# A change to a kernel

A Trainium2 kernel in raw Bass. Each change is traced through the code before it is run; then its result is given, and at the end why.

## The inputs

From the reference program:

~~~python
D_MODEL = 1024
BATCH = 1
SEQ = 512
DEPTH = 1
CHUNK = 64
SGU_BLOCK = 128
D_A = 1024
A_GROUPS = 8
A_GROUP_DIM = D_A // A_GROUPS
D_B = 1024
POOL_WINDOWS = (2, 4, 8, 16)
B_GROUPS = len(POOL_WINDOWS)
B_GROUP_DIM = D_B // B_GROUPS
D_C = 1024
CONV_WIDTH = 3
N_BRANCH = 3
SPLIT_SIZES = (D_A, D_A, D_A, D_B, D_B, D_C, D_C, D_C, D_C, N_BRANCH * D_MODEL)
N_IN = sum(SPLIT_SIZES)
SPLIT_OFFSETS = tuple(int(o) for o in np.cumsum(SPLIT_SIZES)[:-1])
RMS_EPS = 1e-6
LN_EPS = 1e-5
DEPTH_2 = 2
N_EVEN = (DEPTH_2 + 1) // 2
N_ODD = DEPTH_2 // 2
EPS = 1e-6
W_A = 1024
S5_GROUP = 16
S5_GROUPS = W_A // S5_GROUP
S5_STATE = 64
S5_DT_MIN = 1e-3
S5_DT_MAX = 1e-1
W_B = 1024
CONV_K = 31
EV_INNER = W_A + W_B
EV_IN = 2 * W_A + 3 * W_B
GLA_HEADS = 4
GLA_DV = 2048
GLA_DK = GLA_DV // 2
GLA_HK = GLA_DK // GLA_HEADS
GLA_HV = GLA_DV // GLA_HEADS
GLA_LOWRANK = 16
GLA_TAU = 16.0
GLA_CHUNK = 64
OD_IN = 2 * GLA_DK + 2 * GLA_DV + GLA_LOWRANK
_drawn_inputs = setup_inputs
def setup_inputs(seed=0):
    out = dict(first_inputs(seed))
    for name, value in second_inputs(seed + 1).items():
        if name != "x":
            out[name + "_2"] = value
    return out
def setup_inputs(seed=0):
    import zlib
    import numpy as np
    out = dict(_drawn_inputs(seed))
    spreads = {}
    factors = {'sgu_ln_g': 4.017,
     'sgu_ln_b': 8.0,
     'sgu_b': 3.22,
     'pool_b': 8.0,
     'conv_b': 8.0,
     's5_lambda_re_2': 200.0,
     's5_b_glu_2': 8.0,
     'conv_ln_b_2': 3.204,
     's5_lambda_im_2': 28.376,
     's5_log_dt_2': 30.528,
     's5_b_re_2': 38.88,
     's5_b_im_2': 39.656,
     's5_c_re_2': 39.024,
     's5_c_im_2': 38.84}
    for name, (base, spread) in spreads.items():
        noise = np.random.default_rng([zlib.crc32(name.encode()), seed]).standard_normal(out[name].shape)
        drawn = base * np.exp(spread * noise) if base else spread * noise
        out[name] = __import__('jax').numpy.asarray(drawn.astype(out[name].dtype))
    for name, factor in factors.items():
        out[name] = (out[name] * factor).astype(out[name].dtype)
    return out
~~~

## The kernel

This version passes the check below. Parts that the changes do not touch are left out, as marked.

~~~python
from contextlib import ExitStack
import numpy as np
import concourse.bass as bass
from concourse import mybir
F32 = mybir.dt.float32
F32R = mybir.dt.float32r
U32 = mybir.dt.uint32
ALU = mybir.AluOpType
ACT = mybir.ActivationFunctionType
P = 128
SEQ = 512
D = 1024
KT = D // P
TT = SEQ // P
NC = 512
# ... lines 16 to 20 left out
CONV_K = 31
CPAD = CONV_K - 1
# ... lines 23 to 48 left out
def _add(name, chunks=0, side=0, a=0, d=0, lo=None):
    JOBS.append((name, chunks, side, a, d, lo))
def _section(name, a=0, d=0, chunks=4):
    for u in range(2):
        _add(f"{name}.{u}", chunks, 0, a, d)
_add("params", side=1, a=5)
_add("h_t.0", side=4, lo=("h", 4))
_add("h_t.1", side=4, lo=("h", 8))
_section("a_v", a=4)
_add("c_t", side=1, a=8)
_section("a_u", a=4)
_section("a_z", a=4)
for _i in range(4):
    _add(f"w_t.{_i}", side=1, a=2, d=2)
_add("sgu_t", side=1, a=2)
_section("g0", a=4)
for _i in range(2):
    _add(f"k.{_i}", side=1, a=4)
for _i in range(2):
    _add(f"sgu.{_i}", side=1, d=4)
# ... lines 69 to 71 left out
for _i in range(2):
    _add(f"pool.{_i}", side=1, d=4)
# ... lines 74 to 82 left out
_add("u_t.0", side=4, lo=("h", 20))
_add("u_t.1", side=4, lo=("h", 24))
_add("b_vg.0", 4, 0, 4)
_add("b_vg.1", 4, 0, 4)
_section("a_in", a=4)
for _u in range(2):
    _add(f"s5_t.{_u}", side=1, a=4)
for _i in range(4):
    _add(f"s5_z.{_i}", side=1, a=4)
_add("b_vg.2", 4, 0, 4)
_add("b_vg.3", 4, 0, 4)
_section("a_z2", a=4)
_section("b_z2", a=4)
for _i in range(2):
    _add(f"s5_y.{_i}", side=4, a=4)
for _i in range(2):
# ... lines 99 to 109 stand in the diff
NAMES = [j[0] for j in JOBS]
def _sum(column, upto):
    return sum(j[column] for j in JOBS[:upto])
def chunks_before(name):
    return _sum(1, NAMES.index(name))
def used_after(name):
# ... lines 116 to 119 left out
def act_after(name, k=0):
    i = NAMES.index(name)
    return _sum(3, i) + (k if k else JOBS[i][3])
# ... lines 123 to 127 left out
PAIRED = {chunks_before(f"b_vg.{i}") + q for i in range(4) for q in range(4)}
def transfers(n, since=0):
    return sum(2 if m in PAIRED else 1 for m in range(n % RING, n + 1, RING) if m >= since)
SUM_FROM, SUM_TO = chunks_before("a_in.0"), chunks_before("ev_b.0")
# ... lines 132 to 142 left out
    before = 16 * transfers(N_STATIC - RING) + 32
# ... lines 144 to 149 left out
        self.eng, self.sem, self.n, self.base = eng, sem, 0, 0
# ... lines 151 to 156 left out
def three_branch_s5_gla_kernel(nc, a, out):
    ctx = ExitStack()
    with ctx:
        def sem(name):
            return ctx.enter_context(nc.semaphore(name))
# ... lines 162 to 175 left out
        WR = put("WR", "WR", [RING, 2, NC])
        WH = put("WH", "WH", [RING, 2, NC], F32R)
        WL = put("WL", "WL", [RING, 2, NC], F32R)
        HH = put("HH", "HH", [KT, SEQ], F32R)
        HL = put("HL", "HL", [KT, SEQ], F32R)
        YH = put("YH", "YH", [KT, SEQ], F32R)
        YL = put("YL", "YL", [KT, SEQ], F32R)
        ident = put("ident", "ident", [P])
        PRM = put("PRM", "PRM", [8 * N_VEC])
        TMP = put("TMP", "TMP", [2, NC])
        XN0 = put("XN0", "R1", [TT, D])
        V = put("V", "R1", [TT, D])
        CH = put("CH", "R1", [KT, PPAD + SEQ])
        U = put("U", "R2", [KT, SEQ])
        X = put("X", "R3", [TT, D])
        WIN = put("WIN", "R3", [3, PPAD + SEQ])
        M = put("M", "R4", [KT, SEQ])
        XN1 = put("XN1", "R4", [TT, D])
        G = put("G", "R5", [KT, SEQ])
# ... lines 195 to 221 left out
        STAT = put("STAT", "SMALL", [4, 4], skip=272)
        BNA = put("BNA", "SMALL", [4, 2], skip=336)
        EPS = put("EPS", "SMALL", [2], skip=368)
        BNS = put("BNS", "R6", [TT, 2, 6])
        CP = put("CP", "R1", [KT, CPAD + SEQ])
# ... lines 227 to 233 left out
        AZ = put("AZ", "R4", [KT, SEQ])
        BZ = put("BZ", "R5", [KT, SEQ])
        XN2 = put("XN2", "R5", [TT, D])
        MU = put("MU", "R6", [SEQ])
        RS = put("RS", "R6", [SEQ])
        ONES = put("ONES", "R6", [P], skip=2048)
        GLUV = put("GLUV", "R6", [2, NC], skip=4096)
        GATEV = put("GATEV", "R4", [2, NC])
        SQ = put("SQ", "R3", [KT, SEQ])
# ... lines 243 to 255 left out
        LWR = put("LWR", "R4", [KT, LOWRANK], skip=8192)
        LWH = put("LWH", "R4", [KT, P], F32R)
        LWL = put("LWL", "R4", [KT, P], F32R, skip=4096)
# ... lines 259 to 264 left out
        JUNK2 = put("JUNK2", "YL", [2, NC])
# ... lines 266 to 280 left out
        PS = ctx.enter_context(nc.psum_tensor("PS", [P, 8, NC], F32))
        def bank(name, m):
            return PS[:, 4 * (NAMES.index(name) % 2) + m, :]
# ... lines 284 to 290 left out
        banks_act, banks_dve, side_done = sem("banks_act"), sem("banks_dve"), sem("side_done")
        act_seq, dve_seq, pool_seq = sem("act_seq"), sem("dve_seq"), sem("pool_seq")
        h_hi, h_lo, y_hi, y_lo = sem("h_hi"), sem("h_lo"), sem("y_hi"), sem("y_lo")
# ... lines 294 to 307 left out
        pool_rep = sem("pool_rep")
        sgw_masked = sem("sgw_masked")
        tmp_free = sem("tmp_free")
        ya_ready, d_ready, yb_ready, pads = sem("ya_ready"), sem("d_ready"), sem("yb_ready"), sem("pads")
        cpads = sem("cpads")
        x1_done, xn1, sq1, std1, sq2, std2 = (sem(n) for n in (
# ... lines 314 to 321 stand in the diff
        gu_in = sem("gu_in")
        e_abs, g_scan, e_q, e_ke, e_d, dec_in, qd_done, kx_done, qx_done = (sem(n) for n in (
            "e_abs", "g_scan", "e_q", "e_ke", "e_d", "dec_in", "qd_done", "kx_done", "qx_done"))
        lr_out, g_out, kt_out, sc_out, d_out, o_out, ot_out = (sem(n) for n in (
            "lr_out", "g_out", "kt_out", "sc_out", "d_out", "o_out", "ot_out"))
        qk_copied, v_copied, r_copied, kt_copied = (sem(n) for n in (
# ... lines 328 to 335 left out
        def col(name, kt, n=1):
# ... lines 337 to 344 left out
        def correction(b, ri, q, slot):
            seg = S[:, :, FB * b:FB * b + FB, :].rearrange("p r g (s j) -> p r g s j", j=SEG_CH)
            shape = [P, FB, SEG - 1, SEG_CH - 1]
            return (FIX[:, slot], seg[:, ri, :, 1:SEG, 0:SEG_CH - 1],
                    TAB[:, q, FB * b:FB * b + FB, 0:SEG_CH - 1].unsqueeze(2).to_broadcast(shape),
                    seg[:, ri ^ q, :, 0:SEG - 1, SEG_CH - 1:SEG_CH].to_broadcast(shape),
                    ALU.subtract if (ri, q) == (0, 1) else ALU.add)
# ... lines 352 to 355 left out
        def _(sp):
# ... lines 357 to 359 left out
            rows = [("pool_b", 1), ("pool_scale", 1), ("conv_w", 3), ("conv_b", 1), ("norm_pre_2", 2), ("s5_b_glu_2", 1),
                    ("conv_b_2", 1), ("conv_ln_g_2", 1), ("conv_ln_b_2", 1), ("conv_b_pw_2", 1)]
            r0 = 8
            for name, n in rows:
# ... lines 364 to 389 left out
            def unit(name, src, col0, cols=NC):
                for q in range(4):
                    chunk(chunks_before(name) + q, src[q * 2 * P:(q + 1) * 2 * P, col0:col0 + cols])
            def vg_unit(i):
                unit(f"b_vg.{i}", ev_in, EV_IN["b_val"] + 256 * i, D + 256)
            def section(name, src, col0, rows=D):
                n0 = chunks_before(name + ".0")
                per = rows // (2 * P)
                if n0 < RING or summed(n0 + 4) or summed(n0 - 4):
                    for u in range(2):
                        if u and n0 < RING:
                            c_tables()
                        for q in range(per):
                            chunk(n0 + u * per + q, src[q * 2 * P:(q + 1) * 2 * P, col0 + u * NC:col0 + (u + 1) * NC])
                    return
                with sp.Fori(0, 2) as u:
                    for q in range(per):
                        slot = q % RING
                        sp.wait_ge(w_lo, u * per + (n0 + q - RING + 1))
                        sp.dma_start(WR[:, slot, :, :],
                                     src[q * 2 * P:(q + 1) * 2 * P, bass.ds(u * NC + col0, NC)]
                                     .rearrange("(k p) n -> p k n", p=P)).then_inc(w_loaded[slot], 16)
# ... lines 412 to 415 left out
            for m in (d_wt[:, 0], d_wt[:, 1], d_g[:, 0], d_g[:, 1], d_tm):
                for g in range(2):
                    rows, cols = slice(64 * g, 64 * g + 64), slice(64 - 64 * g, P - 64 * g)
                    sp.dma_start(m[rows, :, cols],
                                 TMP[rows, 0, 0:64].unsqueeze(1).to_broadcast([64, PAIRS, 64])).then_inc(zeros_out, 16)
# ... lines 421 to 425 left out
            sp.wait_ge(banks_act, act_after("w_t.3"))
# ... lines 427 to 432 left out
            sp.wait_ge(side_done, side_after("sgu.1"))
# ... lines 434 to 442 left out
            sp.wait_ge(side_done, side_after("pool.1"))
# ... lines 444 to 462 left out
            sp.wait_ge(side_done, side_after("s5_z.3"))
# ... lines 464 to 472 left out
            section("b_z2", ev_in, EV_IN["b_z2"])
            unit("glu.0", a["s5_w_glu_2"][0], 0)
            sp.wait_ge(weights_used, used_after("b_z2.1"))
            vt_in_half(1)
            t6_in_half(1)
# ... lines 478 to 488 stand in the diff
            od_in, od_out = a["od_w_in_2"][0], a["od_w_out_2"][0]
            def head_chunk(n, j, pieces):
                if summed(N_STATIC - 1) and n is N_STATIC and j < RING:
                    sp.wait_ge(w_neg, n + (j - RING + 1) - SUM_FROM)
                else:
                    sp.wait_ge(w_lo, n + (j - RING + 1))
# ... lines 495 to 507 left out
            def head(h, last):
# ... lines 509 to 517 left out
                for u in range(2):
                    for q in range(2):
                        head_chunk(n, out_at(last) + 2 * u + q,
                                   [(0, NC, od_out[bass.ds(h * HV + q * 2 * P, 2 * P), u * NC:(u + 1) * NC])])
# ... lines 522 to 531 left out
        def _(pool):
# ... lines 533 to 535 left out
            pool.memset(EPS[:, 0:1], RMS_EPS).then_inc(consts, 1)
            pool.memset(EPS[:, 1:2], LN_EPS).then_inc(consts, 1)
# ... lines 538 to 570 left out
            pool.wait_ge(banks_act, act_after("params"))
# ... lines 572 to 634 left out
            pool.wait_ge(banks_act, act_after("c_t"))
# ... lines 636 to 651 left out
            pool.wait_ge(side_done, side_after("w_t.3"))
# ... lines 653 to 655 left out
            pool.wait_ge(side_done, side_after("sgu.1"))
# ... lines 657 to 660 left out
            pool.memset(CP[:, :, 0:CPAD], 0.0).then_inc(cpads, 1)
# ... lines 662 to 669 left out
            while n < SEG_CH:
# ... lines 671 to 673 left out
                for i, (y0, y1, op) in enumerate(((by[0], by[1], ALU.subtract), (by[1], by[0], ALU.add))):
# ... lines 675 to 684 left out
            summands = {"a_in": ev_in[:, EV_IN["a_in"]:],
                        "a_z2": ev_in[:, EV_IN["a_z2"]:], "b_z2": ev_in[:, EV_IN["b_z2"]:], "glu": a["s5_w_glu_2"][0],
                        "ev_a": ev_out[0:D, :], "pw": a["conv_w_pw_2"][0]}
            def add_weights(job):
                name, u = job.split(".")
                for q in range(4):
                    n = chunks_before(job) + q
# ... lines 692 to 699 left out
                    pool.dma_start(WL[:, n % RING, :, :],
                                   summands[name][q * 2 * P:(q + 1) * 2 * P, int(u) * NC:int(u) * NC + NC]
                                   .rearrange("(k p) n -> p k n", p=P), accum_op=ALU.add).then_inc(w_summed[n % RING], 16)
            for job in UNITS:
                if summed(chunks_before(job)):
                    add_weights(job)
            pool.wait_ge(sq_used, KT)
            pool.wait_ge(z_norm, KT)
# ... lines 708 to 722 left out
        def _(act):
# ... lines 724 to 729 left out
            def split(count=4):
                for n in range(state["chunk"], min(state["chunk"] + count, N_STATIC)):
                    act.wait_ge(w_loaded[n % RING], 16 * transfers(n))
                    if n >= RING:
                        act.wait_ge(weights_used, n - RING + 1)
                    act.activation(WH[:, n % RING, :, :], WR[:, n % RING, :, :], ACT.Copy).then_inc(w_hi, 1)
                    if summed(n):
                        act.activation(WL[:, n % RING, :, :], WR[:, n % RING, :, :], ACT.Copy, scale=-1.0).then_inc(w_neg, 1)
                state["chunk"] = min(state["chunk"] + count, N_STATIC)
            def rms_tile(x, t, junk, sq, std):
# ... lines 740 to 747 stand in the diff
                    act.activation(HH[:, kt0 + m, :], bank(job, m), ACT.Copy, scale=col(vec, kt0 + m)).then_inc(h_hi, 1)
            def hsplit(n, j0, count, value):
                for j in range(j0, j0 + count):
                    act.wait_ge(w_loaded[j % RING], value)
                    act.wait_ge(weights_used, n + (j - RING + 1))
                    act.activation(WH[:, j % RING, :, :], WR[:, j % RING, :, :], ACT.Copy).then_inc(w_hi, 1)
            def evac(job, outs, func, waits=None, inc=banks_act, **kw):
                act.wait_ge(weights_used if job in UNITS else side_done,
# ... lines 756 to 764 left out
            def value_gate(i):
                evac(f"b_vg.{i}", [CP[:, 2 * i + m, CPAD:] for m in range(2)], ACT.Copy)
                via_tmp(f"b_vg.{i}", ACT.Sigmoid, GATEV, range(2, 4))
            def via_tmp(job, func, to=TMP, banks=range(4), **kw):
                act.wait_ge(weights_used, used_after(job))
                for m in banks:
# ... lines 771 to 773 left out
                    act.activation(to[:, state["hi"] % 2, :], bank(job, m), func, **extra).then_inc(banks_act, 1)
                    state["hi"] += 1
            def y_halves(ready, count, src, kts):
                for kt in kts:
                    act.wait_ge(ready, count(kt))
                    act.activation(YH[:, kt, :], src(kt), ACT.Copy).then_inc(y_hi, 1)
            act.wait_ge(consts, 2)
            load_sqrt()
# ... lines 782 to 784 left out
            act.wait_ge(side_done, side_after("params"))
            for i, n in enumerate((116, 128, 120)):
                act.activation(PRM[:, 128 * i:128 * i + n], bank("params", i)[:, 0:n], ACT.Copy).then_inc(banks_act, 1)
            act.activation(LS[:, 0:3, :].rearrange("p i r -> p (i r)"), bank("params", 3)[:, 0:96], ACT.Copy).then_inc(banks_act, 1)
            act.activation(DCOL[:, :], bank("params", 3)[:, 96:P], ACT.Copy).then_inc(banks_act, 1)
            act.wait_ge(banks_act, act_after("params"))
# ... lines 791 to 804 left out
            def v_free(m):
                act.wait_ge(side_done, side_after("h_t.1"))
            split()
            evac("a_v.0", [V[:, m, 0:NC] for m in range(4)], ACT.Gelu_apprx_tanh, waits=v_free)
            split()
            evac("a_v.1", [V[:, m, NC:D] for m in range(4)], ACT.Gelu_apprx_tanh)
            act.wait_ge(side_done, side_after("c_t"))
            for i, (lags, sign) in enumerate(((GRE, 1.0), (GNI, -1.0))):
                for m in range(2):
                    for g in range(2):
                        half = slice(64 * g, 64 * g + 64)
                        src = bank("c_t", 2 * (i ^ g) + m).rearrange("p (r g q) -> p r g q", g=2, q=S5_GROUP)
                        act.activation(lags[half, 16 * m:16 * m + 16, 0, :], src[half, :, g, :], ACT.Copy, scale=sign).then_inc(banks_act, 1)
# ... lines 818 to 822 left out
            act.activation(STAT[:, 2, :], BNA[:, :, 1], ACT.Sqrt, bias=EPS[:, 1:2]).then_inc(v_std, 1)
            split()
            act.wait_ge(zeros_out, 16 * 10)
            via_tmp("a_z.0", ACT.Silu)
            split()
            via_tmp("a_z.1", ACT.Silu)
            act.wait_ge(pool_t, 1)
            for i in range(4):
                act.wait_ge(side_done, side_after(f"w_t.{i}"))
                for ri in range(2):
                    act.activation(WTS[0:64, ri, 8 * i:8 * i + 8, :],
                                   bank(f"w_t.{i}", 2 * ri)[0:64, :].rearrange("p (r n) -> p r n", r=8),
                                   ACT.Copy).then_inc(banks_act, 1)
            for m in range(2):
                if not m:
                    act.wait_ge(side_done, side_after("sgu_t"))
                act.activation(SGWT[:, 4 * m:4 * m + 4, :], bank("sgu_t", m).rearrange("p (g i) -> p g i", g=4),
                               ACT.Copy).then_inc(banks_act, 1)
# ... lines 841 to 845 left out
            for i in range(2):
                act.wait_ge(side_done, side_after(f"k.{i}"))
                if i:
                    act.wait_ge(lagged, 1)
                for m in range(4):
                    half, r0 = slice(64 * (m % 2), 64 * (m % 2) + 64), 8 * (m // 2)
                    act.activation(KS[half, r0:r0 + 8, :, :], bank(f"k.{i}", m)[half, :].rearrange("p (r l q) -> p r l q", r=8, l=T4),
                                   ACT.Copy).then_inc(banks_act, 1)
# ... lines 854 to 893 left out
            via_tmp("c_z.0", ACT.Silu)
            y_halves(tmp_free, lambda kt: 8 + kt + 1, lambda kt: U[:, kt, :], range(4))
            split()
            via_tmp("c_z.1", ACT.Silu)
# ... lines 898 to 905 left out
            load_sqrt()
            act.wait_ge(h_lo, 16)
# ... lines 908 to 923 left out
            for u in range(2):
# ... lines 925 to 928 left out
                for j in range(T4):
                    act.activation(AS[:, u, :, j, :], bank(f"a_in.{u}", j).rearrange("p (g q) -> p g q", q=S5_GROUP),
                                   ACT.Copy).then_inc(banks_act, 1)
# ... lines 932 to 934 left out
            for i in range(4):
                act.wait_ge(side_done, side_after(f"s5_z.{i}"))
                for m in range(4):
                    r0 = 8 * i + 4 * (m % 2)
                    act.activation(S[:, m // 2, r0:r0 + 4, 1:NCH],
                                   bank(f"s5_z.{i}", m).rearrange("p (r c) -> p r c", c=NCH)[:, :, 0:NCH - 1],
                                   ACT.Copy).then_inc(banks_act, 1)
# ... lines 942 to 947 left out
            evac("a_z2.0", [chunked(AZ[:, m, :]) for m in range(4)], ACT.Silu)
            split()
            evac("a_z2.1", [chunked(AZ[:, 4 + m, :]) for m in range(4)], ACT.Silu)
            split()
            act.wait_ge(carried, 1)
            evac("b_z2.0", [BZ[:, m, :] for m in range(4)], ACT.Silu)
            split()
            for m in range(4):
                act.wait_ge(side_done, side_after("s5_y.0", m + 1))
                act.activation(BZ[:, 4 + m, :], bank("b_z2.1", m), ACT.Silu).then_inc(banks_act, 1)
            for i in range(2):
                for m in range(4):
                    act.wait_ge(side_done, side_after(f"s5_y.{i}", m + 1) if i else side_after("s5_y.0"))
                    kt = 4 * i + m
                    dst = YT[:, :, kt * P:(kt + 1) * P].rearrange("c t (x q) -> c x t q", q=S5_GROUP)
                    act.activation(dst, bank(f"s5_y.{i}", m).rearrange("p (x t q) -> p x t q", x=8, t=T4),
                                   ACT.Gelu_apprx_tanh).then_inc(banks_act, 1)
            for i in range(2):
                for m in range(4):
                    act.wait_ge(side_done, side_after(f"y_t.{i}", m + 1))
                    act.activation(YH[:, 4 * i + m, :], bank(f"y_t.{i}", m), ACT.Copy).then_inc(y_hi, 1)
            def ya_halves(kts):
                for kt in kts:
                    act.wait_ge(tmp_free, 24 + kt + 1)
# ... lines 972 to 990 stand in the diff
                    act.activation(CP[:, kt, CPAD:], CP[:, kt, CPAD:], ACT.Silu, scale=col("ln_g2", kt),
# ... lines 992 to 1002 stand in the diff
                if u:
                    split()
                for m in range(4):
                    kt = 4 * u + m
                    act.wait_ge(banks_dve, dve_after(f"pw.{u}", m + 1))
                    act.activation(HH[:, kt, :], BZ[:, kt, :], ACT.Copy).then_inc(h_hi, 1)
            split()
            load_sqrt()
            act.wait_ge(h_lo, 40)
# ... lines 1012 to 1029 left out
            act.activation(LR[0:LOWRANK, :], PS[0:LOWRANK, 0, :], ACT.Copy).then_inc(banks_act, 1)
# ... lines 1031 to 1037 left out
            def head(h, last):
# ... lines 1039 to 1047 left out
                for m in range(2):
                    seq.wait(m + 3)
                    act.activation(ET[:, m, :], ET[:, m, :], ACT.Ln, bias=1.0).then_inc(e_abs, 1)
# ... lines 1051 to 1063 left out
                seq.inc(act.activation(STAT[:, 2, 0:1], EPS[:, 0:1], ACT.Silu))
                hsplit(n, QK_AT, 3, loaded(h, QK_AT, last))
                act.wait_ge(weights_used, n + 8)
                for m in range(4):
                    act.activation(RR[:, m, :], B[m], ACT.Silu).then_inc(r_copied, 1)
# ... lines 1069 to 1073 left out
                seq.inc(act.activation(STAT[:, 2, 0:1], EPS[:, 0:1], ACT.Sqrt))
# ... lines 1075 to 1079 left out
                act.activation(STAT[:, 1, :], STAT[:, 0, :], ACT.Sqrt, scale=1.0 / HV, bias=EPS[:, 0:1]).then_inc(o_std, 1)
# ... lines 1081 to 1091 left out
            for t in range(TT):
                for u in range(2):
# ... lines 1094 to 1096 left out
                    if u == 0:
                        act.wait_ge(sq5, 3 * t + 1)
                        act.activation(STAT[:, 1, t:t + 1], STAT[:, 0, t:t + 1], ACT.Copy, scale=1.0 / D, bias=RMS_EPS).then_inc(sq5, 1)
                act.wait_ge(sq5, 3 * t + 3)
                act.activation(STAT[:, 0, t:t + 1], STAT[:, 2, t:t + 1], ACT.Sqrt, scale=1.0 / D,
                               bias=STAT[:, 1, t:t + 1]).then_inc(std5, 1)
        @block.vector
        def _(dve):
            seq = Order(dve, dve_seq)
            state = {"chunk": 0, "via": 0}
            def split(count=4):
                for n in range(state["chunk"], min(state["chunk"] + count, N_STATIC)):
                    if summed(n):
                        continue
                    s = n % RING
                    dve.wait_ge(w_hi, n + 1)
                    dve.tensor_tensor(WL[:, s, :, :], WR[:, s, :, :], WH[:, s, :, :].bitcast(F32),
                                      ALU.subtract).then_inc(w_lo, SUM_TO - SUM_FROM + 1 if n == SUM_TO else 1)
                state["chunk"] = min(state["chunk"] + count, N_STATIC)
            def done(job):
                dve.wait_ge(weights_used if job in UNITS else side_done,
                            used_after(job) if job in UNITS else side_after(job))
# ... lines 1119 to 1126 left out
            def turned(job, kt0, vec, version):
                for m in range(4):
                    kt = kt0 + m
                    dve.wait_ge(h_hi, 8 * version + kt + 1)
                    dve.scalar_tensor_tensor(HL[:, kt, :], bank(job, m), col(vec, kt), HH[:, kt, :].bitcast(F32),
                                             ALU.mult, ALU.subtract).then_inc(h_lo, 1)
            def hsplit(n, j0, count):
                for j in range(j0, j0 + count):
                    s = j % RING
                    dve.wait_ge(w_hi, n + (j + 1))
                    dve.tensor_tensor(WL[:, s, :, :], WR[:, s, :, :], WH[:, s, :, :].bitcast(F32),
                                      ALU.subtract).then_inc(w_lo, 1)
            def y_low(version, src, kts):
                for kt in kts:
                    dve.wait_ge(y_hi, 8 * version + kt + 1)
                    dve.tensor_tensor(YL[:, kt, :], src(kt), YH[:, kt, :].bitcast(F32), ALU.subtract).then_inc(y_lo, 1)
            def h_low(version, src, kts):
                for kt in kts:
                    dve.wait_ge(h_hi, 8 * version + kt + 1)
                    dve.tensor_tensor(HL[:, kt, :], src(kt), HH[:, kt, :].bitcast(F32), ALU.subtract).then_inc(h_lo, 1)
            def times_tmp(dsts, src=TMP):
                for i, (job, m, d) in enumerate(dsts):
                    dve.wait_ge(banks_act, act_after(job, m + 1))
# ... lines 1150 to 1157 left out
            dve.wait_ge(banks_act, act_after("params"))
# ... lines 1159 to 1167 left out
            for t in range(TT):
                dve.wait_ge(banks_act, act_after("a_v.1", t + 1))
# ... lines 1170 to 1172 left out
                dve.bn_aggr(BNA[:, t, :], BNS[:, t, :, :]).then_inc(v_std, 1)
# ... lines 1174 to 1199 left out
            for i in range(2):
                dve.wait_ge(banks_act, act_after(f"k.{i}"))
# ... lines 1202 to 1231 left out
            def windows(k):
                w = POOL_WINDOWS[k]
                for kt in (2 * k, 2 * k + 1):
                    dve.wait_ge(banks_act, act_after(f"b_p.{kt // 4}", kt % 4 + 1))
# ... lines 1236 to 1264 left out
            for i in range(2):
                done(f"pool.{i}")
                for m in range(4):
# ... lines 1268 to 1273 left out
                    if m == 0:
                        dve.wait_ge(banks_act, act_after(f"b_z.{i}"))
# ... lines 1276 to 1294 left out
            dve.wait_ge(banks_act, act_after("g1.1"))
# ... lines 1296 to 1299 left out
            for u in range(2):
                split()
                done(f"c_c.{u}")
                dve.wait_ge(banks_act, act_after(f"c_h.{u}"))
# ... lines 1304 to 1306 left out
                dve.wait_ge(side_done, side_after("pool.1"))
# ... lines 1308 to 1333 left out
            dve.wait_ge(banks_act, act_after("g2.1"))
# ... lines 1335 to 1341 left out
            for t in range(TT):
                dve.tensor_tensor(X[:, t, 0:NC], bank("w_out.0", t), X[:, t, 0:NC], ALU.add).then_inc(banks_dve, 1)
# ... lines 1344 to 1349 left out
            for t in range(TT):
                tile_done("w_out.1", t, 0)
                dve.tensor_tensor(X[:, t, NC:D], bank("w_out.1", t), X[:, t, NC:D], ALU.add).then_inc(banks_dve, 1)
# ... lines 1353 to 1373 left out
            def recurrence():
# ... lines 1375 to 1378 left out
                dve.wait_ge(banks_act, act_after("s5_z.3"))
# ... lines 1380 to 1414 left out
                dve.memset(BNA[:, 0, 0:1], 0.0).then_inc(carried, 1)
                used = [last, last]
                for b in range(FIX_BLOCKS):
# ... lines 1418 to 1429 left out
                    if b % 4 == 3:
                        seq.wait(used[1])
                        dve.memset(BNA[:, 0, 0:1], 0.0).then_inc(fixed, 1)
            def convolve(n):
                for kt, k, s in todo[conv["i"]:conv["i"] + n]:
                    w = PRM[:, 8 * (VEC_CONV + k) + kt:8 * (VEC_CONV + k) + kt + 1]
                    if k == 0:
                        dve.wait_ge(tmp_free, 18 + 2 * (kt // 2))
                        if kt >= 2:
                            dve.wait_ge(conv_done, kt - 1)
                        conv[s] = seq.inc(dve.tensor_scalar(TMP[:, s, :], CP[:, kt, 0:SEQ], w, col("conv_b_2", kt), ALU.mult, ALU.add))
                    else:
                        seq.wait(conv[s])
                        last = k == CONV_K - 1
                        o = dve.scalar_tensor_tensor(CP[:, kt, CPAD:] if last else TMP[:, s, :], CP[:, kt, k:k + SEQ], w,
                                                     TMP[:, s, :], ALU.mult, ALU.add)
                        if last:
                            o.then_inc(conv_done, 1)
                        else:
                            conv[s] = seq.inc(o)
                    conv["i"] += 1
# ... lines 1451 to 1454 left out
            convolve(28)
            gate_value(1)
            convolve(92)
# ... lines 1458 to 1464 left out
            convolve(58)
            for i in range(2):
                for m in range(4):
                    kt = 4 * i + m
                    dve.wait_ge(y_hi, 24 + kt + 1)
                    dve.tensor_tensor(YL[:, kt, :], bank(f"y_t.{i}", m), YH[:, kt, :].bitcast(F32), ALU.subtract).then_inc(y_lo, 1)
                    dve.tensor_tensor(YA[:, kt, :], bank(f"y_t.{i}", m), AZ[:, kt, :], ALU.mult).then_inc(banks_dve, 1)
                    convolve(i)
            dve.memset(ONES[:, :], 1.0 / D).then_inc(ones_in, 1)
            seq.wait()
# ... lines 1475 to 1496 stand in the diff
            for kt in range(KT + 2):
                if kt < KT:
                    dve.tensor_tensor(CP[:, kt, CPAD:], CP[:, kt, CPAD:], RS[:, :], ALU.mult).then_inc(z_norm, 1)
                if kt >= 2:
                    y_low(4, lambda kt: CP[:, kt, CPAD:], [kt - 2])
            for u in range(2):
                if u:
                    split()
                done(f"pw.{u}")
                if u == 0:
                    dve.wait_ge(banks_act, act_after("b_z2.1"))
                for m in range(4):
                    kt = 4 * u + m
                    dve.scalar_tensor_tensor(BZ[:, kt, :], bank(f"pw.{u}", m), col("b_pw", kt), BZ[:, kt, :],
# ... lines 1511 to 1516 left out
            dve.wait_ge(banks_act, act_after("ev_a.1"))
            done("ev_b.0")
            for t in range(TT):
                dve.tensor_tensor(YO[:, t, 0:NC], bank("ev_b.0", t), YO[:, t, 0:NC], ALU.add).then_inc(banks_dve, 1)
# ... lines 1521 to 1527 left out
            for t in range(TT):
                tile_done("ev_b.1", t, TT - 1)
                dve.tensor_tensor(YO[:, t, NC:D], bank("ev_b.1", t), YO[:, t, NC:D], ALU.add).then_inc(banks_dve, 1)
# ... lines 1531 to 1545 left out
            dve.tensor_tensor(LWL[:, :, 0:LOWRANK], LWR[:, :, :], LWH[:, :, 0:LOWRANK].bitcast(F32), ALU.subtract).then_inc(lw_lo, 1)
# ... lines 1547 to 1552 left out
            def head(h, last):
# ... lines 1554 to 1556 left out
                for m in range(2):
                    dve.wait_ge(e_abs, h * 2 + (m + 1))
                    dve.scalar_tensor_tensor(ET[:, m, :], B[m], 0.0, ET[:, m, :], ALU.min, ALU.subtract).then_inc(g_read, 1)
# ... lines 1560 to 1569 left out
                dve.tensor_tensor(KX[:, :, :].rearrange("p k (c t) -> p (k c) t", t=CHUNK),
                                  b4[:, :, CHUNK - 1:CHUNK].to_broadcast([P, 2 * GCH, CHUNK]), b4, ALU.subtract).then_inc(g_scan, 1)
# ... lines 1572 to 1581 left out
                dve.memset(BNA[:, 0, 0:1], 0.0).then_inc(qx_done, 1)
# ... lines 1583 to 1593 left out
                dve.memset(BNA[:, 0, 1:2], 0.0).then_inc(kx_done, 1)
# ... lines 1595 to 1630 left out
                for m in range(5):
# ... lines 1632 to 1634 left out
                    if m:
                        dve.wait_ge(o_hi, h * 4 + m)
                        dve.tensor_tensor(OL[:, m - 1, :], RR[:, m - 1, :], OH[:, m - 1, :].bitcast(F32), ALU.subtract).then_inc(o_lo, 1)
# ... lines 1638 to 1676 left out
        def _(pe):
            state = {"n": 0}
            def free(name):
                i = NAMES.index(name)
                if i < 2:
                    return
                prev = JOBS[i - 2]
                if _sum(3, i - 1):
                    pe.wait_ge(banks_act, _sum(3, i - 1))
                if _sum(4, i - 1):
                    pe.wait_ge(banks_dve, _sum(4, i - 1))
                if prev[5]:
                    pe.wait_ge(h_lo if prev[5][0] == "h" else y_lo, prev[5][1])
# ... lines 1690 to 1695 left out
            def unit(n0, out_banks, acts, kt_ready, rows, tok=None, slot0=0, per=4, chunks=None, bank_ready=None,
                     by_tile=False):
                if by_tile:
                    for m in range(4):
                        for q in range(4):
                            if m == 0:
                                low_ready(n0 + q)
                            for kk in range(2):
                                kt = 2 * q + kk
                                if m == 0:
                                    kt_ready(kt)
                                for i, (wi, ai) in enumerate(halves):
                                    mm = pe.matmul(out_banks[m], tok(acts(kt)[ai], m), (WH, WL)[wi][:, q, kk, :],
                                                   start=(kt == 0 and i == 0), stop=(kt == KT - 1 and i == 2))
                            if m == 3:
                                mm.then_inc(weights_used, 1)
                            elif q == 3:
                                mm.then_inc(tiles_done, 1)
                    return
                for q in chunks or range(per):
                    s = (slot0 + q) % RING
                    low_ready(n0 + q)
                    for kk in range(2):
                        kt = 2 * q + kk
                        kt_ready(kt)
                        for m in range(4):
                            if bank_ready and kt == 0:
                                bank_ready(m)
                            for i, (wi, ai) in enumerate(halves):
                                w, x = (WH, WL)[wi], acts(kt)[ai]
                                if rows:
                                    st, mv = tok(x, m), w[:, s, kk, :]
                                else:
                                    st, mv = w[:, s, kk, m * P:(m + 1) * P], x
                                mm = pe.matmul(out_banks[m], st, mv, start=(kt == 0 and i == 0), stop=(kt == 2 * per - 1 and i == 2))
                    mm.then_inc(weights_used, 1)
# ... lines 1732 to 1737 left out
            def ready(s, version):
                return lambda kt: pe.wait_ge(s, 8 * version + min(kt, 7) + 1)
            H, Y = acts_of(HH, HL), acts_of(YH, YL)
            def section(name, acts, r, rows=False, tok=tile, per=4, units=(0, 1), by_tile=False):
                for u in units:
                    job = f"{name}.{u}"
                    free(job)
                    unit(chunks_before(job), [bank(job, m) for m in range(4)], acts, r if u == 0 else (lambda kt: None),
                         rows, tok, per=per, by_tile=by_tile and u == 1)
            def turn(job, srcs):
                free(job)
                for m, four in enumerate(srcs):
# ... lines 1750 to 1753 left out
                    mm.then_inc(side_done, 1)
            def turn_tokens(job, x, s, tok=tile):
                for i in range(2):
                    free(f"{job}.{i}")
                for t in range(TT):
                    pe.wait_ge(s, t + 1)
                    for kt in range(KT):
                        mm = pe.transpose(tok(bank(f"{job}.{kt // 4}", kt % 4), t), x[:, t, kt * P:(kt + 1) * P],
                                          ident[:, :])
                        if t == TT - 1:
                            mm.then_inc(side_done, 1)
# ... lines 1765 to 1770 left out
            pe.transpose(bank("params", 3)[:, 0:P], PRL[:, :], ident[:, :]).then_inc(side_done, 1)
# ... lines 1772 to 1779 left out
            mm.then_inc(side_done, 1)
# ... lines 1781 to 1783 left out
            for i in range(4):
# ... lines 1785 to 1792 left out
                mm.then_inc(side_done, 1)
# ... lines 1794 to 1797 left out
            mm.then_inc(side_done, 1)
# ... lines 1799 to 1801 left out
            for i in range(2):
                free(f"k.{i}")
# ... lines 1804 to 1812 left out
                mm.then_inc(side_done, 1)
            pe.wait_ge(v_done, 4)
            for i in range(2):
                free(f"sgu.{i}")
                if i == 0:
                    pe.wait_ge(banks_act, act_after("sgu_t"))
# ... lines 1819 to 1823 left out
                mm.then_inc(side_done, 1)
            section("b_p", H, ready(h_lo, 0))
            section("w_a", Y, ready(y_lo, 0))
            section("b_z", H, ready(h_lo, 0))
            pe.wait_ge(pw_in, 16)
            for i in range(2):
                free(f"pool.{i}")
# ... lines 1831 to 1837 left out
                mm.then_inc(side_done, 1)
            section("g1", H, ready(h_lo, 0))
            section("c_h", H, ready(h_lo, 0))
            section("w_b", Y, ready(y_lo, 1))
            section("c_c", H, ready(h_lo, 0))
            section("g2", H, ready(h_lo, 0))
            section("c_b", H, ready(h_lo, 0))
            section("c_z", H, ready(h_lo, 0))
            section("w_c", Y, ready(y_lo, 2))
            section("w_out", H, ready(h_lo, 1), rows=True, by_tile=True)
            turn_tokens("u_t", XN1, xn1)
            section("b_vg", H, ready(h_lo, 2), units=(0, 1))
            section("a_in", H, ready(h_lo, 2), rows=True, tok=strided)
            for u in range(2):
                pe.wait_ge(banks_act, act_after(f"a_in.{u}"))
                free(f"s5_t.{u}")
# ... lines 1854 to 1858 left out
                mm.then_inc(side_done, 1)
            pe.wait_ge(wt_in, 32)
            for i in range(4):
                free(f"s5_z.{i}")
                pe.wait_ge(banks_act, act_after("s5_t.0" if i < 2 else "s5_t.1"))
# ... lines 1864 to 1868 left out
                mm.then_inc(side_done, 1)
            section("b_vg", H, ready(h_lo, 2), units=(2, 3))
            section("a_z2", H, ready(h_lo, 2))
            section("b_z2", H, ready(h_lo, 2))
            for i in range(2):
                free(f"s5_y.{i}")
# ... lines 1875 to 1877 left out
                for r in range(PAIRS // 2):
# ... lines 1879 to 1881 left out
                    pe.matmul(o, S[:, 0, pr, :], VT[i][:, 0, r, :], start=False, stop=False)
                    mm = pe.matmul(o, S[:, 1, pr, :], VT[i][:, 1, r, :], start=False, stop=True)
                    if r % 4 == 3:
                        mm.then_inc(side_done, 1)
            for i in range(2):
                turn(f"y_t.{i}", [[(YT[:, t, (4 * i + m) * P:(4 * i + m + 1) * P],
# ... lines 1888 to 1909 stand in the diff
            A, B = [PS[:, m, :] for m in range(4)], [PS[:, 4 + m, :] for m in range(4)]
            nowait = lambda kt: None
            unit(N_STATIC, B, H, ready(h_lo, 5), False, chunks=(0, 1, 2),
                 bank_ready=lambda m: pe.wait_ge(h_lo, 40 + m + 1))
            pe.wait_ge(lw_lo, 1)
            pe.wait_ge(h_lo, 48)
            for kt in range(KT):
                for i, (wi, ai) in enumerate(halves):
                    mm = pe.matmul(A[0], (LWH, LWL)[wi][:, kt, :], (HH, HL)[ai][:, kt, :],
                                   start=(kt == 0 and i == 0), stop=(kt == KT - 1 and i == 2))
            mm.then_inc(lr_out, 1)
            unit(N_STATIC, B, H, nowait, False, chunks=(3,))
            pe.wait_ge(banks_act, act_after("lr"))
# ... lines 1923 to 1939 left out
            def head(h, last):
# ... lines 1941 to 1948 left out
                unit(n + V_AT, A, H, nowait, True, tile, bank_ready=lambda m: pe.wait_ge(y2_add, h * 8 + (4 + m + 1)))
                pe.wait_ge(g_read, h * 2 + 2)
                unit(n + R_AT, B, H, nowait, False)
# ... lines 1952 to 1989 left out
                if not last:
                    pe.wait_ge(st_done, h * HST + HST)
                    unit(n + QK_AT, B, H, nowait, False, chunks=(0, 1))
# ... lines 1993 to 1997 left out
                if not last:
                    unit(n + QK_AT, B, H, nowait, False, chunks=(2, 3))
# ... lines 2000 to 2008 left out
                unit(n + (out_at(last) + 2), A, O, nowait, True, strided, slot0=2, per=2)
# ... lines 2010 to 2027 left out
~~~

## The check

Each version is built for the chip and then run in the instruction-level simulator with its race detector on. The run must end, and the outputs must be finite and agree with the reference within bounds. A version can fail by a data race, a semaphore race, a deadlock, NaN or inf, wrong values, a read of memory that it has not written, or a refusal by the build. The simulator fills memory that was never written with NaN and refuses most reads of bytes that still belong to an earlier tile.

## Change 1, to the kernel above

~~~diff
--- before.py
+++ after.py
@@ -99,11 +99,11 @@
     _add(f"y_t.{_i}", side=4, d=4)
 _section("glu", a=4)
 _add("ev_a.0", 4, 0, 4)
-_add("mean", side=1, d=1)
+_add("moments", side=1, a=1, d=1)
 _add("ev_a.1", 4, 0, 4)
-_add("var")
 _section("pw", d=4)
 _section("ev_b", d=4)
+_add("regroup")
 _add("u2_t.0", side=4, lo=("h", 44))
 _add("u2_t.1", side=4, lo=("h", 48))
 _add("lr", a=1)
@@ -314,8 +314,8 @@
             "x1_done", "xn1", "sq1", "std1", "sq2", "std2"))
         states, conv_done = sem("states"), sem("conv_done")
         powers, carried, fixed = sem("powers"), sem("carried"), sem("fixed")
-        var_read, z_cent, z_sq, z_norm, z_act, ones_in = (sem(n) for n in (
-            "var_read", "z_cent", "z_sq", "z_norm", "z_act", "ones_in"))
+        z_cent, z_sq, z_norm, z_act, ones_in = (sem(n) for n in (
+            "z_cent", "z_sq", "z_norm", "z_act", "ones_in"))
         sq3, std3, x2_done, sq4, std4, xn2 = (sem(n) for n in ("sq3", "std3", "x2_done", "sq4", "std4", "xn2"))
         lw_in, lw_zero, lw_hi, lw_lo, gla_consts = (sem(n) for n in (
             "lw_in", "lw_zero", "lw_hi", "lw_lo", "gla_consts"))
@@ -478,11 +478,12 @@
             unit("glu.1", a["s5_w_glu_2"][0], NC)
             ev_out = a["ev_w_out_2"][0]
             section("ev_a", ev_out[0:D, :], 0)
+            unit("pw.0", a["conv_w_pw_2"][0], 0)
             sp.wait_ge(sq_used, KT)
             sp.dma_start(X1[:, :, :], by_chunk(d_x1)).then_inc(x1_in, 16)
             sp.wait_ge(banks_dve, dve_after("y_t.1"))
             sp.dma_start(LWR[:, :, :], a["od_w_in_2"][0][:, 6 * D:6 * D + LOWRANK].rearrange("(k p) n -> p k n", p=P)).then_inc(lw_in, 16)
-            section("pw", a["conv_w_pw_2"][0], 0)
+            unit("pw.1", a["conv_w_pw_2"][0], NC)
             section("ev_b", ev_out[D:2 * D, :], 0)
             sp.wait_ge(weights_used, used_after("pw.1"))
             sp.dma_start(PROW0[:, :], a["norm_post_2"][0:1, :].broadcast_to([P, D])).then_inc(prow0_in, 16)
@@ -740,8 +741,8 @@
                 act.activation(junk, x, ACT.Square, accum_out=STAT[:, 0, t:t + 1]).then_inc(sq, 1)
                 act.wait_ge(sq, t + 1)
                 act.activation(STAT[:, 1, t:t + 1], STAT[:, 0, t:t + 1], ACT.Sqrt, scale=1.0 / D, bias=EPS[:, 0:1]).then_inc(std, 1)
-            def load_sqrt():
-                act.activation(BNA[:, 0, 0:1], EPS[:, 0:1], ACT.Sqrt)
+            def load_sqrt(i=0):
+                act.activation(BNA[:, i, 0:1], EPS[:, 0:1], ACT.Sqrt)
             def turned(job, kt0, vec):
                 for m in range(4):
                     act.wait_ge(side_done, side_after(job, m + 1))
@@ -972,19 +973,22 @@
                     act.activation(HH[:, kt, :], YA[:, kt, :], ACT.Copy).then_inc(h_hi, 1)
             split()
             via_tmp("glu.0", ACT.Sigmoid, GLUV, bias=lambda m: col("b_glu", m))
-            split()
             ya_halves(range(4))
+            split()
             via_tmp("glu.1", ACT.Sigmoid, GLUV, bias=lambda m: col("b_glu", 4 + m))
             ya_halves(range(4, 8))
             split()
             act.wait_ge(h_lo, 32)
             evac("ev_a.0", [YO[:, m, 0:NC] for m in range(4)], ACT.Copy)
+            split(1)
             for kt in range(KT):
                 act.wait_ge(z_cent, kt + 1)
                 act.activation(SQ[:, kt, :], CP[:, kt, CPAD:], ACT.Square).then_inc(z_sq, 1)
+            load_sqrt(2)
             split(1)
             act.wait_ge(sq_used, KT)
-            act.activation(RS[:, :], bank("var", 0), ACT.Sqrt, bias=EPS[:, 0:1]).then_inc(var_read, 1)
+            act.activation(RS[:, :], bank("moments", 1), ACT.Sqrt, bias=EPS[:, 0:1]).then_inc(banks_act, 1)
+            act.activation(BNA[:, 3, 0:1], EPS[:, 0:1], ACT.Silu)
             def z_silu(kts):
                 for kt in kts:
                     act.wait_ge(z_norm, kt + 1)
@@ -992,11 +996,11 @@
                                    bias=col("ln_b2", kt)).then_inc(z_act, 1)
                     act.wait_ge(z_act, kt + 1)
                     act.activation(YH[:, kt, :], CP[:, kt, CPAD:], ACT.Copy).then_inc(y_hi, 1)
+            z_silu(range(3))
             split(1)
-            z_silu(range(4))
+            z_silu(range(3, 6))
             split(1)
-            z_silu(range(4, KT))
-            split(1)
+            z_silu(range(6, KT))
             evac("ev_a.1", [YO[:, m, NC:D] for m in range(4)], ACT.Copy)
             split()
             for u in range(2):
@@ -1475,22 +1479,22 @@
             convolve(20)
             for u in range(2):
                 if u:
-                    convolve(10)
+                    convolve(2)
                     h_low(3, lambda kt: YA[:, kt, :], range(4))
-                    convolve(10)
+                    convolve(14)
                 dve.wait_ge(banks_dve, dve_after(f"y_t.{u}"))
                 times_tmp([(f"glu.{u}", m, YA[:, 4 * u + m, :]) for m in range(4)], GLUV)
             h_low(3, lambda kt: YA[:, kt, :], range(4, 8))
             convolve(len(todo))
             split(SUM_TO - state["chunk"])
-            done("mean")
+            done("moments")
             dve.wait_ge(conv_done, 8)
             for kt in range(KT):
-                o = dve.tensor_tensor(CP[:, kt, CPAD:], CP[:, kt, CPAD:], bank("mean", 0), ALU.subtract)
+                o = dve.tensor_tensor(CP[:, kt, CPAD:], CP[:, kt, CPAD:], bank("moments", 0), ALU.subtract)
                 o.then_inc(z_cent, 1)
             dve.wait_ge(z_cent, 8)
             dve.memset(BNA[:, 0, 0:1], 0.0).then_inc(banks_dve, 1)
-            dve.wait_ge(var_read, 1)
+            dve.wait_ge(banks_act, act_after("moments"))
             seq.inc(dve.reciprocal(RS[:, :], RS[:, :]))
             seq.wait()
             dve.wait_ge(z_sq, 8)
@@ -1888,22 +1892,30 @@
                                     lambda m=m: pe.wait_ge(banks_act, act_after(f"s5_y.{i}", m + 1))) for t in range(T4)]
                                   for m in range(4)])
             section("glu", Y, ready(y_lo, 3))
-            section("ev_a", H, ready(h_lo, 3), rows=True, units=(0,))
+            def mean(kts):
+                for kt in kts:
+                    pe.wait_ge(conv_done, kt + 1)
+                    mm = pe.matmul(bank("moments", 0), ONES[:, :], CP[:, kt, CPAD:], start=(kt == 0), stop=(kt == KT - 1))
+                if kts[-1] == KT - 1:
+                    mm.then_inc(side_done, 1)
+            def ev_a(u, chunks):
+                unit(chunks_before(f"ev_a.{u}"), [bank(f"ev_a.{u}", m) for m in range(4)], H,
+                     ready(h_lo, 3) if u == 0 else (lambda kt: None), True, tile, chunks=chunks)
+            free("ev_a.0")
+            ev_a(0, (0, 1))
             pe.wait_ge(ones_in, 1)
-            pe.wait_ge(conv_done, 8)
-            free("mean")
-            for kt in range(KT):
-                mm = pe.matmul(bank("mean", 0), ONES[:, :], CP[:, kt, CPAD:], start=(kt == 0), stop=(kt == KT - 1))
-            mm.then_inc(side_done, 1)
+            free("moments")
+            mean(range(6))
+            ev_a(0, (2, 3))
             free("ev_a.1")
-            ev_banks = [bank("ev_a.1", m) for m in range(4)]
-            unit(chunks_before("ev_a.1"), ev_banks, H, lambda kt: None, True, tile, chunks=(0,))
-            free("var")
+            ev_a(1, (0,))
+            mean(range(6, KT))
+            ev_a(1, (1,))
             for kt in range(KT):
                 pe.wait_ge(z_sq, kt + 1)
-                mm = pe.matmul(bank("var", 0), ONES[:, :], SQ[:, kt, :], start=(kt == 0), stop=(kt == KT - 1))
+                mm = pe.matmul(bank("moments", 1), ONES[:, :], SQ[:, kt, :], start=(kt == 0), stop=(kt == KT - 1))
                 mm.then_inc(sq_used, 1)
-            unit(chunks_before("ev_a.1"), ev_banks, H, lambda kt: None, True, tile, chunks=(1, 2, 3))
+            ev_a(1, (2, 3))
             section("pw", Y, ready(y_lo, 4))
             section("ev_b", H, ready(h_lo, 4), rows=True, tok=strided, by_tile=True)
             turn_tokens("u2_t", XN2, xn2, strided)
~~~

### Trace

1. The hunks, in order.
 - Job table: `mean` becomes `moments` (side 1, act 1, dve 1), `var` goes, and an empty `regroup` enters after `ev_b`. Touches bank parity and the ACT sums from moments on.
 - Semaphores: `var_read` is dropped.
 - SP queue: the `pw` section becomes `unit("pw.0")` before the X1 load and `unit("pw.1")` after the LWR load.
 - `load_sqrt(i=0)`: the target column becomes `BNA[:, i, 0:1]`.
 - ACT: the `split()` for glu.1 moves after `ya_halves(range(4))`; single splits move; `load_sqrt(2)` and a Silu into `BNA[:, 3, 0:1]` are added; the variance comes from `bank("moments", 1)` and increments `banks_act`; `z_silu` goes in groups 3, 3, 2.
 - DVE: `convolve(10)`, `convolve(10)` become 2 and 14; the waits are renamed.
 - PE: the mean, the variance and the ev_a chunks are interleaved anew.

2. Bank parity. Let e be the index of ev_a.0. Old: mean e+1, ev_a.1 e+2, var e+3, pw.0 e+4, pw.1 e+5, ev_b e+6 and e+7, u2_t.0 e+8. New: moments e+1, ev_a.1 e+2, pw.0 e+3, pw.1 e+4, ev_b e+5 and e+6, regroup e+7, u2_t.0 e+8. So u2_t and `lr` keep their parity. `lr` is read from `PS[0:LOWRANK, 0, :]`, so it is even, and e is even. Thus ev_a.0 has banks 0-3, moments 4-7, ev_a.1 0-3, pw.0 4-7, pw.1 0-3, ev_b.0 4-7, ev_b.1 0-3, u2_t.0 0-3, u2_t.1 4-7. Neighbours still alternate except at `regroup`, which u2_t.0 follows.

3. Does `free` still protect the reuses? `free("u2_t.0")` looks at ev_b.1 and waits for `banks_dve` through it, the right job. `free("u2_t.1")` looks at regroup; the sums run through ev_b.1 and so include ev_b.0, the real last user of banks 4-7. `free("moments")` waits for `banks_act` through glu.1, the last user of banks 4-7. `free("pw.0")` waits for the ACT and DVE sums through moments: bank 4 is released by the DVE memset after `z_cent` 8, bank 5 by the ACT Sqrt. Closed.

4. Do the counters increment in table order? ACT issues four for ev_a.0, then the one on RS, then ev_a.1's. The table has moments between these two. DVE issues its moments memset before any pw increment. `side_done` gets its one increment only in the call where `kts[-1] == KT - 1`: `range(6)` ends at 5 and adds none, `range(6, KT)` ends at 7 and adds one. Closed.

5. Do the PSUM groups disturb each other? The mean accumulates in bank 4 with `start=(kt == 0)` and `stop=(kt == KT - 1)`, while ev_a runs in banks 0-3. The Trainium skill's PSUM page says that a clearing matmul affects only its own 2 KiB bank, so the suspended mean group survives the ev_a starts. The variance starts in bank 5 while DVE may still read bank 4; different banks do not collide. In ev_a, `kt = 2 * q + kk` gives 0-3 for chunks (0, 1) and 4-7 for (2, 3), so each group has one start and one stop.

6. The mean now reads CP while the convolution runs. `mean(range(6))` waits `conv_done` kt+1. The last tap writes `CP[:, kt, CPAD:]` and increments; DVE's queue is strict FIFO, and the existing line `dve.wait_ge(conv_done, kt - 1)` uses the same one-per-kt order: kt=2 needs one, so kt 0 finishes first. The exact order of `todo` is left out. While PE reads kt 0, DVE may write CP of a later kt, other bytes. The subtraction that overwrites kt 0 comes after `done("moments")`, incremented by the last mean matmul; matmuls complete in order, so all eight reads are over. ONES is covered by `ones_in`.

7. ACT split count. With glu.0 at chunk G: the glu.0 split is G..G+3, glu.1's G+4..G+7, ev_a.0's G+8..G+11, then singles. Old singles: one after the squares and three around `z_silu`. New: one before the squares, one after, two between the `z_silu` groups. Both make four, G+12..G+15, so later splits are unchanged. RING appears as 4 in the slots (`by_tile` indexes q directly); its definition is left out.

8. Deadlock around glu? ACT runs `ya_halves(range(4))` before splitting glu.1. It waits `tmp_free` 25..28, from DVE's `times_tmp` for glu.0, which needs only glu.0's ACT output. DVE then does two taps and `h_low` 0-3, waiting `h_hi` 25..28 from those same halves, then 14 taps, then glu.1. PE's glu.1 waits for the later split, which waits only for glu.0 chunks used. No cycle. Fewer taps here are made up by `convolve(len(todo))`.

9. Deadlock around moments? PE: ev_a.0 chunks 0-1 (`h_lo` 25..28), mean 0-5, chunks 2-3, then `free("ev_a.1")`, which needs ACT's ev_a.0 evacuation (`h_lo` 32, from DVE before its remaining taps). None of these `h_lo` counts needs the mean.
 `ev_a(1, (0,))` needs G+12, split directly after that evacuation and before the `z_cent` wait. Had it stayed after the squares, mean 6-7 would be stuck behind it; it does not.
 Then mean 6-7, DVE centres, ACT squares, ACT splits G+13, PE's `ev_a(1, (1,))`, then the variance, then `sq_used` 8. ACT's `split(1)` stands before `act.wait_ge(sq_used, KT)`, so G+13 does not wait on the variance. Closed.

10. The tail. RS increments `banks_act`; DVE waits `act_after("moments")`, takes the reciprocal, normalises after `z_sq` 8. At DVE's kt=3 `y_low` needs the half of kt 1, which `z_silu(range(3))` supplies; at kt=5 it needs kt 3, from the second group. Between them ACT splits G+14 and G+15, needing weights used only through G+11, all done. ev_a.1 chunks 2-3 then complete before `evac("ev_a.1")`.

11. SP order. pw.0 chunk loads stand before the X1 load; their slots are freed by the splits G+12..G+15, the last needing `z_norm` 6. That chain contains neither `x1_in` nor `lw_in` in the printed lines. The old `section` took its direct branch because `summed(n0 - 4)` holds for ev_a.1, so source slices and chunk numbers are identical. X1 still follows `sq_used`. The wait inside `chunk` is left out but receives the same chunk numbers.

12. BNA writes. BNA is four rows of two floats at 336-367; EPS begins at 368. Rows 2 and 3, column 0, are in bounds, distinct from the `BNA[:, 0, 0:1]` that DVE resets at nearly the same time. Old statistics in these rows were consumed long before, with many ACT-DVE waits since. The outputs are dummies and EPS is initialised; SBUF operands are legal for ScalarE.

13. Removed waits. `var_read` is replaced by `act_after("moments")`; `free("var")` guarded bank 4 after the mean, and the variance is now in bank 5, covered by `free("moments")`. The PE wait on `conv_done` 8 is replaced by per-kt waits reaching 8.

14. No fault found. The riskiest new access is PE's mean read of CP during the convolution, closed by `pe.wait_ge(conv_done, kt + 1)` before and `done("moments")` after; the tightest ordering is the G+12 split, closed by `split(1)` ahead of the squares. The forecast is a pass, with residual doubt in the left-out helpers.

Verdict before the run: it passes the check (chance of passing: 88 in 100).

### Result

The version passed the check. It also gave the right result on a Trainium2 chip.

## Why change 1 passed

A near version deadlocked:

~~~text
DeadlockException: Deadlock detected!
simulate(): machine quiescent with 41 timeline(s) still parked — deadlock:
  core 0 I-1004: parked on SemWait { wait: SyncWait { sync_type: semaphore, id: 155, ant_name: Some("sq_used"), wait_mode: sem_ge_imm, wait_value: Some(8), wait_reg: None }, receive_overhead_ns: 0 }
  core 0 I-11171: parked on SemWait { wait: SyncWait { sync_type: semaphore, id: 185, ant_name: Some("z_sq"), wait_mode: sem_ge_imm, wait_value: Some(1), wait_reg: None }, receive_overhead_ns: 29 }
[cut]
~~~

From that version to this one:

~~~diff
--- before.py
+++ after.py
@@ -104,4 +104,5 @@
 _section("pw", d=4)
 _section("ev_b", d=4)
+_add("regroup")
 _add("u2_t.0", side=4, lo=("h", 44))
 _add("u2_t.1", side=4, lo=("h", 48))
@@ -478,9 +479,10 @@
             ev_out = a["ev_w_out_2"][0]
             section("ev_a", ev_out[0:D, :], 0)
+            unit("pw.0", a["conv_w_pw_2"][0], 0)
             sp.wait_ge(sq_used, KT)
             sp.dma_start(X1[:, :, :], by_chunk(d_x1)).then_inc(x1_in, 16)
             sp.wait_ge(banks_dve, dve_after("y_t.1"))
             sp.dma_start(LWR[:, :, :], a["od_w_in_2"][0][:, 6 * D:6 * D + LOWRANK].rearrange("(k p) n -> p k n", p=P)).then_inc(lw_in, 16)
-            section("pw", a["conv_w_pw_2"][0], 0)
+            unit("pw.1", a["conv_w_pw_2"][0], NC)
             section("ev_b", ev_out[D:2 * D, :], 0)
             sp.wait_ge(weights_used, used_after("pw.1"))
~~~

The riskiest place is SP's load order against ACT's earlier `split(1)`. ACT now splits one chunk before the loop of `ACT.Square`, and that chunk is the first of pw.0. Printed code shows this backwards: DVE splits ev_b.0 before `done("pw.1")`, and ACT's pw.1 halves wait for DVE's pw.1 results, so ACT's `if u:` split must be ev_b.0. The split after ev_a.1's evacuation is then pw.1, and the four single splits are pw.0.

`act.wait_ge(w_loaded[n % RING], ...)` therefore needs a pw.0 load before any square. `unit("pw.0", a["conv_w_pw_2"][0], 0)` ahead of `sp.wait_ge(sq_used, KT)` supplies it.

In the near version the pw loads followed that wait. ACT waited for pw.0, PE for a square, and SP for the variance matmuls. I-1004 parked on `sq_used` 8 fits SP, and I-11171 on `z_sq` 1 fits PE's first variance matmul. Engine names and the parked ACT wait are not in the cut message, so the pairing is likely. Before the change, `split(1)` stood after the squares, so the same SP order closed no cycle.

The deciding rule comes from the code: a load queued behind a wait must not feed work that the wait depends on. The mean reads stay ordered by `conv_done` kt+1 and `done("moments")`.

The trace in hindsight. Step 11 came nearest, placing pw.0's loads before the X1 wait, but did not see that the squares need them.

Step 1, "the `split()` for glu.1 moves": the moved split is ev_a.0's.

Step 2, "so it is even, and e is even": PE writes `lr` into `A[0]` directly, so that read says nothing about its index. PE waits `h_lo` 40 + m + 1 for the banks of `B` and `h_lo` 48 for `A[0]`, so u2_t.0 has banks 4-7 and e is odd. In steps 2, 3, 5 and 13 banks 0-3 and 4-7 change places; the alternation, and what rests on it, stands.

Step 7, "Both make four, G+12..G+15": the count is four, the chunks are pw.0's, G+16..G+19. The three whole splits before them are glu.1, ev_a.0 and ev_a.1, G+4..G+15, not G..G+11.

Step 8, "before splitting glu.1": the moved split is ev_a.0's. "PE's glu.1 waits for the later split" is false too: its weights come from the split in front of `via_tmp("glu.0", ...)`, and the later one waits for glu.1's chunks used (slots taken as four).

Step 9, "split directly after that evacuation": G+12 is split before it. "mean 6-7 would be stuck" is also false, since chunk 0 was already split. "ACT splits G+13" is false as well: the split after the squares is G+17, and G+13 was split together with G+12, so `ev_a(1, (1,))` does not wait for the squares.

Step 10, "splits G+14 and G+15": G+18 and G+19, needing weights used through G+14 and G+15 (slots taken as four).

Step 11, "the last needing `z_norm` 6": the ev_a.1 splits precede the squares.

Step 14 repeats the G+12 error.

The pass settles the doubt over left-out helpers for this build.

To carry over. When a weight split moves ahead of other work on one engine, count from the last split back to find which chunk it takes, and check that its load is not queued behind a wait which that work must satisfy.
